# A change to a kernel

A Trainium2 kernel in raw Bass. Each change is traced through the code before it is run; then its result is given, and at the end why.

## The inputs

From the reference program:

~~~python
D_MODEL = 1024
BATCH = 1
SEQ = 256
DEPTH = 2
DEC_BATCH = 8
DEC_SEQ = 4
PAST_LEN = 1024
PAGE_SIZE = 128
N_EVEN = (DEPTH + 1) // 2
N_ODD = DEPTH // 2
D_FF = 2816
EPS = 1e-6
H_A = 8
DH_A = 64
H_IDX = 16
D_IDX = 64
TOPK_MAX = 256
IDX_Q_BLOCK = 64
H_B = 8
DH_B = 64
R_DECAY = 64
R_AAA = 64
R_GATE = 128
D_B_IN = 3 * H_B * DH_B + R_DECAY + R_AAA + R_GATE
LNX_EPS = 64e-5
H_C = 4
DK_C = 64
DV_C = 128
ROPE_BASE = 10000.0
H_D = 4
DK_D = 64
DV_D = 128
CONV_W = 4
CHUNK = 64
D_AB_IN = 3 * H_A * DH_A + H_IDX * D_IDX + D_IDX + H_IDX + D_B_IN
D_AB_OUT = H_A * DH_A + H_B * DH_B
D_CD_IN = 2 * H_C * DK_C + 2 * H_C * DV_C + 2 * H_D * DK_D + 2 * H_D * DV_D + 2 * H_D
D_CD_OUT = H_C * DV_C + H_D * DV_D
kernel_name = 'hybrid_dsa_rwkv7_retnet_mlstm_step'
F32 = jnp.float32
~~~

The reference program's inputs, by name, type and shape:

~~~text
x_prompt: float32 [1, 256, 1024]
x_sample: float32 [8, 4, 1024]
cache_k: float32 [1, 80, 128, 8, 64]
cache_v: float32 [1, 80, 128, 8, 64]
cache_kidx: float32 [1, 80, 128, 64]
state_rwkv: float32 [1, 8, 8, 64, 64]
state_shift: float32 [1, 8, 1792]
state_ret: float32 [1, 8, 4, 64, 128]
state_mlstm_C: float32 [1, 8, 4, 128, 64]
state_mlstm_n: float32 [1, 8, 4, 64]
state_mlstm_m: float32 [1, 8, 4]
state_conv: float32 [1, 8, 3, 512]
page_table: int32 [8, 8]
norm_g: float32 [2, 6, 1024]
ffn_wg: float32 [2, 2, 1024, 2816]
ffn_wu: float32 [2, 2, 1024, 2816]
ffn_wd: float32 [2, 2, 2816, 1024]
ab_w_in: float32 [1, 1024, 4432]
ab_w_out: float32 [1, 1024, 1024]
kidx_g: float32 [1, 64]
rwkv_mu: float32 [1, 1792]
rwkv_w0: float32 [1, 512]
rwkv_w2: float32 [1, 64, 512]
rwkv_a0: float32 [1, 512]
rwkv_a2: float32 [1, 64, 512]
rwkv_g2: float32 [1, 128, 512]
rwkv_kk: float32 [1, 512]
rwkv_ka: float32 [1, 512]
rwkv_rk: float32 [1, 8, 64]
rwkv_lnx_g: float32 [1, 512]
rwkv_lnx_b: float32 [1, 512]
cd_w_in: float32 [1, 1024, 3080]
cd_w_out: float32 [1, 1024, 1024]
ret_gn: float32 [1, 4, 128]
conv_w: float32 [1, 4, 512]
conv_b: float32 [1, 512]
mlstm_if_b: float32 [1, 2, 4]
mlstm_gn: float32 [1, 4, 128]
~~~

## The kernel

This version passes the check below. Parts that the changes do not touch are left out, as marked.

~~~python
from contextlib import ExitStack
import numpy as np
import concourse.bass as bass
from concourse import mybir
F32 = mybir.dt.float32
I32 = mybir.dt.int32
ALU = mybir.AluOpType
ACT = mybir.ActivationFunctionType
AX_X = mybir.AxisListType.X
P = 128
D_MODEL, D_FF = 1024, 2816
KT = D_MODEL // P
FT = D_FF // P
TP = 256
NB, TS = 8, 4
NS = NB * TS
NT = TP + NS
# ... lines 18 to 35 left out
        sb, sem = self.sb, self.sem
# ... lines 37 to 81 left out
    def sb(self, name, shape, dt=F32, ctx=None):
        return self.place(name, shape, dt, ctx)[0]
# ... lines 84 to 338 left out
def tile(a, n):
    return a[:, n] if isinstance(n, int) else a[:, bass.ds(n, 1)].rearrange("p a t -> p (a t)")
# ... lines 341 to 350 left out
        def sb(n, shape, dt=F32):
            return c.sb(f"{n}{f}", shape, dt, ctx=ctx)
# ... lines 353 to 493 left out
    def one(u, i=0):
# ... lines 495 to 497 left out
        for half in range(2):
# ... lines 499 to 546 left out
        mm = pe.matmul(c.banks[7][0:n, i:i + 1], c.rstd[0:1, t0:t0 + n], c.ones[0:1, 0:1], start=True, stop=True)
# ... lines 548 to 592 left out
CH = 5
L = 64
# ... lines 595 to 598 left out
def rwkv_stage(c, z, vtok, ymix):
    nc = c.nc
    c.limit = nc.sbuf_top
    S = {}
    for n in ("mix_loaded", "par_loaded", "state_loaded", "shift_ready", "mixed", "lora_in", "lora_sum", "lora_out", "ld_done", "cum_done", "w_done",
# ... lines 604 to 606 left out
              "i0_sum", "i0_out", "ub_done", "ss_sum", "ss_out", "mean_sum", "yc_done", "yc_sq", "var_sum", "var_sd", "var_rows", "var_all", "yn_done", "zeroed"):
        S[n] = c.stage_sem(n + "_rk")
    with ExitStack() as ctx:
        def sb(n, shape):
            return c.sb(n + "_rk", shape, ctx=ctx)
# ... lines 612 to 644 left out
        rows8 = xflat[0:8, (CH + 1) * HP * L:(CH + 1) * HP * L + NT]
        I0 = xflat[:, (CH + 2) * HP * L:(CH + 3) * HP * L].rearrange("p (h a n) -> p h a n", h=HP, a=2)
        block = ctx.enter_context(nc.Block())
        B = c.banks
# ... lines 649 to 652 left out
        def half(q):
            return slice(q * 64, q * 64 + 64)
# ... lines 655 to 677 left out
        def _(dve):
# ... lines 679 to 698 left out
            dve.tensor_scalar(rows8, B[4][0:8, 0:NT], 1e-24, None, ALU.max).then_inc(S["kk_max"], 1)
# ... lines 700 to 706 left out
            dve.reciprocal(rows8, rows8).then_inc(S["kk_rows"], 1)
# ... lines 708 to 807 left out
            dve.wait_ge(S["mean_sum"], HP)
            for h in range(HP):
                dve.scalar_tensor_tensor(e2[:, h], B[h][:, 0:NT], -1.0 / 64, yT[:, h], ALU.mult, ALU.add).then_inc(S["yc_done"], 1)
            dve.wait_ge(S["var_sd"], 1)
            dve.reciprocal(rows8, rows8).then_inc(S["var_rows"], 1)
            for h in range(HP):
                dve.wait_ge(S["var_all"], h + 1)
# ... lines 815 to 822 left out
        def _(act):
# ... lines 824 to 839 left out
            act.activation(rows8, rows8, ACT.Sqrt).then_inc(S["kk_sd"], 1)
# ... lines 841 to 877 left out
            for h in range(HP):
                act.wait_ge(S["yc_done"], h + 1)
                act.activation(f2[:, h], e2[:, h], ACT.Square).then_inc(S["yc_sq"], 1)
            act.wait_ge(S["var_sum"], 1)
            act.activation(rows8, B[4][0:8, 0:NT], ACT.Sqrt, scale=1.0 / 64, bias=c.eps[0:8, 3:4]).then_inc(S["var_sd"], 1)
        @block.tensor
        def _(pe):
# ... lines 885 to 899 left out
            for h in range(HP):
                pe.matmul(B[4 + h][:, 0:NT], pair_rows[:, h], rows8, start=True, stop=True).then_inc(S["kk_all"], 1)
# ... lines 902 to 1042 left out
            for h in range(HP):
                pe.matmul(B[h][:, 0:NT], c.half_ones[:, :], yT[:, h], start=True, stop=True).then_inc(S["mean_sum"], 1)
            pe.wait_ge(S["ss_out"], HP)
            for h in range(HP):
                pe.wait_ge(S["yc_sq"], h + 1)
                mm = pe.matmul(B[4][0:8, 0:NT], pair_cols[:, h], f2[:, h], start=(h == 0), stop=(h == HP - 1))
            mm.then_inc(S["var_sum"], 1)
            pe.wait_ge(S["var_rows"], 1)
            for h in range(HP):
                pe.matmul(B[4 + h][:, 0:NT], pair_rows[:, h], rows8, start=True, stop=True).then_inc(S["var_all"], 1)
# ... lines 1053 to 1069 left out
def dsa_stage(c, z, vtok, ymix, idx):
    nc = c.nc
    c.limit = nc.sbuf_top
    S = {n: c.stage_sem(n + "_ds") for n in (
        "par_loaded", "ki_sq", "ki_sum", "ki_sd", "ki_done", "wi_sum", "wi_done", "qi_done", "qz_zero", "qz_done",
        "ip_sum", "ip_rel", "ip_acc", "is_sum", "is_rel", "is_used", "is_out",
        "tp_max", "tp_rep", "mp_done", "q_moved", "ts_max", "ts_rep", "ms_done",
        "sp_sum", "ri_done", "nb_done", "sp_exp", "pn_done", "pt_sum", "pt_out", "op_sum", "op_out",
        "ks_sum", "ks_out", "mb_sum", "mb_done", "ss_nb", "ss_exp", "ss_norm", "st_sum", "st_out", "pv_sum", "pv_out", "kv_used")}
    kv_landed = [c.stage_sem(f"kv_landed{i}") for i in range(6)]
    with ExitStack() as ctx:
        def sb(n, shape, dt=F32):
            return c.sb(n + "_ds", shape, dt, ctx=ctx)
# ... lines 1083 to 1131 left out
        B = c.banks
        q, k, qz_src, ki = z[:, 0:4], z[:, 4:8], z[:, 8:16], z[:, 30]
        def half(u):
            return slice(u * 64, u * 64 + 64)
# ... lines 1136 to 1192 left out
        def _(pe):
# ... lines 1194 to 1200 left out
            for u in range(16):
                t, j, p_ = u // 8, (u // 2) % 4, u % 2
                if u >= 4:
                    pe.wait_ge(S["ip_rel"], u - 3)
                for e in range(2):
                    mm = pe.matmul(B[2 + u % 4][:, e * TP:(e + 1) * TP], qz_src[half(p_), 2 * j + e, t * P:(t + 1) * P], ki[half(p_), 0:TP],
# ... lines 1207 to 1248 left out
            def values(h):
                hp, p_ = h // 2, h % 2
# ... lines 1251 to 1253 left out
                if p_ == 0 and hp >= 1:
                    pe.wait_ge(S["op_out"], hp)
                for kt in range(2):
                    mm = pe.matmul(B[4][half(p_), 0:TP], vtok[:, kt, h * 64:h * 64 + 64], pt[:, h % 2, kt], start=(kt == 0), stop=(kt == 1))
# ... lines 1258 to 1396 left out
        def _(dve):
# ... lines 1398 to 1408 left out
            for p_ in range(2):
                last = dve.tensor_copy(qi[half(p_), :, p_], qz_src[half(p_), :, TP:NT].rearrange("p h (b t) -> p b h t", t=TS))
# ... lines 1411 to 1413 left out
            for u in range(16):
                t, j, p_ = u // 8, (u // 2) % 4, u % 2
                dve.wait_ge(S["ip_rel"], u + 1)
                for e in range(2):
                    h = 2 * (2 * j + e) + p_
# ... lines 1419 to 1439 left out
            for h in range(HP):
                for p_ in range(2):
                    last = dve.tensor_copy(qz[half(p_), :, h, (2 * h + p_) * TS:(2 * h + p_) * TS + TS],
                                           q[half(p_), h, TP:NT].rearrange("p (b t) -> p b t", t=TS))
# ... lines 1444 to 1553 left out
        for half in range(2):
# ... lines 1555 to 1567 left out
                if i < 2:
                    act.wait_ge(v_sum, 2 * w + i + 1)
                else:
                    act.wait_ge(c.pair_done, first + npairs + 2 * w + 2)
                act.activation(vtok[0:n, 3 * w + i], c.banks[4 + i][0:n, :], ACT.Copy, scale=rt[0:n, i:i + 1]).then_inc(v_done, 1)
    def vector(dve):
        project_dve(c, dve, z, z_done, npairs, npairs + AHEAD, first, pre)
        for u in range(npairs + AHEAD, npairs + 5):
            split_pair(c, dve, first, u)
        dve.wait_ge(c.pair_done, first + 13)
        for half in range(2):
            dve.tensor_tensor(z[:, 16 + half], c.banks[half][:, 0:NT], c.rstd[:, :], ALU.mult)
    c.pairs += npairs + 5
    return Stage(sync, tensor, scalar, vector)
SEQ = TP + TS - 1
ST_COLS = 384
EXT = 3 + TP
class CdParams:
    def __init__(self, c, ctx):
        def sb(n, shape, src=None):
            t = c.sb(n + "_cm", shape, ctx=ctx)
            self.loads.append((t, src or n))
            return t
        self.loads = []
        self.loaded = c.stage_sem("cd_params_loaded")
        self.par = sb("par", [P, 8 + 4 * 5 + 2], "cd_par")
        self.ifb = sb("ifb", [4, 2])
        self.cs = sb("cs", [P, 2, NT])
        self.rot = sb("rot", [P, P])
        self.dmask, self.dms = sb("dmask", [P, 4, TP]), sb("dms", [NS, 4, NS])
# ... lines 1598 to 1605 stand in the diff
        self.bm = sb("bm", [NS, NB])
        self.convT = sb("convT", [P, 4, NB, 3])
        self.n = len(self.loads)
    def load(self, c, eng):
        for t, src in self.loads:
            eng.dma_start(t[:], c.ins[src]).then_inc(self.loaded, 16)
def cd_mix_stage(c, z, vtok, ymix, params):
    nc = c.nc
    c.limit = nc.sbuf_top
    S = {n: c.sem(n + "_cm") for n in (
        "n_loaded", "rs_loaded", "c_loaded", "rot_sum", "rope_done", "qdec_done", "ext_pad", "conv_out", "conv_done", "silu_done",
# ... lines 1617 to 1623 stand in the diff
        p_ = params
        par, ifb, cs, rot, dmask, dms, gq, wS, lmask, lms = p_.par, p_.ifb, p_.cs, p_.rot, p_.dmask, p_.dms, p_.gq, p_.wS, p_.lmask, p_.lms
        head_cols, head_rows, sel, selq, rows, m0, bm, convT = p_.head_cols, p_.head_rows, p_.sel, p_.selq, p_.rows, p_.m0, p_.bm, p_.convT
        gn, tap, g4 = par[:, 0:8], par[:, 8:28].rearrange("p (a i) -> p a i", i=5), par[:, 28:30]
        spare = c.ring[:, :].rearrange("p s a k m -> p (s a k m)")
        rs0 = spare[:, 0:2048].rearrange("p (b h e) -> p b h e", b=NB, h=2)
        c0t = spare[:, 2048:4096].rearrange("p (b h e) -> p b h e", b=NB, h=2)
        c0 = spare[:, 4096:6144].rearrange("p (b h d) -> p b h d", b=NB, h=4)
        ext = spare[:, 6144:6144 + 4 * 315].rearrange("p (a n) -> p a n", a=4)
        spare2 = c.down[:, :].rearrange("p s k m -> p (s k m)")
        scT = spare2[:, 0:8 * ST_COLS].rearrange("p (h n) -> p h n", h=8)
        E = spare2[:, 8 * ST_COLS:12 * ST_COLS].rearrange("p (h n) -> p h n", h=4)
        n0 = spare2[0:NB, 5376:5632]
        n0t = sb("n0t", [P, NB, 2])
        tmp = sb("tmp", [P, 2, NT])
        qdec, qsc, qn = sb("qdec", [P, 2, NS]), sb("qsc", [P, 2, NS]), sb("qn", [P, 2, NS])
# ... lines 1640 to 1648 stand in the diff
        kw, kws = sb("kw", [P, 3, 256]), sb("kws", [P, 3, 256])
        wt = sb("wt", [P, 3, 4])
        guT = sb("guT", [P, 3, 4])
# ... lines 1652 to 1659 stand in the diff
        rows8 = hd[0:8, :]
        rsp = spare2[:, 4608:4864].rearrange("p (h e) -> p h e", h=2)
        csp = spare2[:, 4864:5120].rearrange("p (h d) -> p h d", h=4)
        nsp = spare2[0:1, 5120:5376]
        block = ctx.enter_context(nc.Block())
        B = c.banks
        vc, vd = vtok[:, 0:3], vtok[:, 3:6]
        Q, K, GC, OG = z[:, 0:2], z[:, 2:4], z[:, 4:8], z[:, 12:16]
        def half(u):
            return slice(u * 64, u * 64 + 64)
        def seqs_(ap):
            return ap.rearrange("p (b t) -> p b t", t=TS)
        def seqs(ap):
            return ap[..., TP:NT].rearrange("p (b t) -> p b t", t=TS)
        @block.sync
        def _(sp):
            for dst, src in ((n0[:, :], "n0"), (n0t[:, :, :], "n0t")):
                sp.dma_start(dst, c.ins[src]).then_inc(S["n_loaded"], 16)
            sp.dma_start(rs0, c.ins["rs0"]).then_inc(S["rs_loaded"], 16)
            sp.dma_start(c0t, c.ins["c0t"]).then_inc(S["c_loaded"], 16)
            sp.dma_start(c0, c.ins["c0"]).then_inc(S["c_loaded"], 16)
            sp.wait_ge(S["conv_out"], 2)
            c.store(sp, c.outs["conv"], clast[:, :, :])
            sp.wait_ge(S["gate_arg"], 1)
            c.store(sp, c.outs["m"], mnew[:, :])
            sp.wait_ge(S["rp_out"], 1)
            c.store(sp, c.outs["ret_p"], rsp[:, :, :])
            sp.wait_ge(S["rn_out"], 4)
            c.store(sp, c.outs["ret_s"], rs0)
            sp.wait_ge(S["cp_out"], 1)
            c.store(sp, c.outs["C_p"], csp[:, :, :])
            sp.wait_ge(S["cn_out"], 4)
            c.store(sp, c.outs["C_s"], c0)
            sp.wait_ge(S["n_out"], 2)
            c.store(sp, c.outs["n_p"], nsp[:, :])
            c.store(sp, c.outs["n_s"], n0[:, :])
# ... lines 1696 to 1702 stand in the diff
                c.link(dve, "dve", ins)
            dve.wait_ge(params.loaded, 16 * params.n)
            ln(dve.tensor_scalar(gx, z[0:4, 17], ifb[:, 1:2], None, ALU.add))
            ln(dve.tensor_scalar(gn_, gx, -1.0, None, ALU.mult))
            dve.tensor_tensor(ge, gx, gn_, ALU.min).then_inc(S["gate_x"], 1)
            dve.tensor_scalar(gx, gx, 0.0, None, ALU.min)
            dve.tensor_scalar(gu, z[0:4, 16], ifb[:, 0:1], None, ALU.add)
            for i in range(4):
                dve.wait_ge(S["rot_sum"], i + 1)
                dve.tensor_tensor(tmp[:, 0], z[:, i], cs[:, 0], ALU.mult)
                ln(dve.tensor_tensor(tmp[:, 1], B[i][:, 0:NT], cs[:, 1], ALU.mult))
                dve.tensor_tensor(z[:, i], tmp[:, 0], tmp[:, 1], ALU.add).then_inc(S["rope_done"], 1)
                dve.wait_ge(S["rope_done"], i + 1)
            dve.tensor_tensor(qdec[:, :, :], Q[:, :, TP:NT], gq[:, :, :], ALU.mult).then_inc(S["qdec_done"], 1)
            dve.wait_ge(S["gate_ln"], 1)
            ln(dve.tensor_tensor(gx, gx, ge, ALU.subtract))
# ... lines 1719 to 1724 stand in the diff
            dve.tensor_scalar(negM[:, :], gM, -1.0, None, ALU.mult)
            dve.tensor_tensor(seqs(gsc), m0[:, 1:].rearrange("p (b a) -> p b a", a=1).to_broadcast([4, NB, TS]), seqs(gM), ALU.subtract)
            ln(dve.tensor_tensor(gem, gb, gM, ALU.add))
            dve.tensor_scalar(gws[:, 0:TP], gu[:, 0:TP], gM[:, TP - 1:TP], None, ALU.subtract)
            dve.tensor_tensor(seqs(gws), seqs(gu), gM[:, SEQ::TS].rearrange("p (b a) -> p b a", a=1).to_broadcast([4, NB, TS]), ALU.subtract)
            dve.tensor_tensor(car[:, :], m0[:, 1:], gM[:, SEQ::TS], ALU.subtract)
            dve.tensor_copy(mnew[:, 0:1], gem[:, TP - 1:TP])
            dve.tensor_copy(mnew[:, 1:], gem[:, SEQ::TS]).then_inc(S["gate_arg"], 1)
            for h in range(4):
                dve.wait_ge(S["s_sum"], h + 1)
                dve.tensor_tensor(scT[:, h, 0:TP], B[h][:, 0:TP], dmask[:, h], ALU.mult)
# ... lines 1736 to 1741 stand in the diff
                                         wS[0:n, i].rearrange("p (h a) -> p h a", a=1).to_broadcast([n, 4, 64]), ALU.mult)
            last.then_inc(S["kt_out"], 1)
            dve.wait_ge(S["gut_sum"], 1)
            dve.tensor_copy(guT[:, 0:2], B[7][:, 0:8].rearrange("p (i h) -> p i h", i=2))
            ln(dve.tensor_copy(guT[0:NS, 2], B[7][0:NS, 8:12]))
            for h in range(4):
                dve.wait_ge(S["m_sum"], h + 1)
                bk = B[6 + h % 2]
                dve.scalar_tensor_tensor(E[:, h, 0:TP], bk[:, 0:TP], guT[:, 0, h:h + 1], lmask[:, :], ALU.add, ALU.min)
                dve.scalar_tensor_tensor(E[:, h, TP:ST_COLS], bk[:, P:TP], guT[:, 1, h:h + 1], lmask[:, 0:P], ALU.add, ALU.min)
                dve.scalar_tensor_tensor(Es[:, h], bk[0:NS, TP:NT], guT[0:NS, 2, h:h + 1], lms[:, :], ALU.add, ALU.min).then_inc(S["e_arg"], 1)
            def ret_values(hp):
                if hp:
                    dve.wait_ge(S["rn_sum"], 1)
                for p_ in range(2):
                    h = 2 * hp + p_
                    last = dve.tensor_tensor(VB[:, p_], vc[0:NS, 2, h * P:h * P + P].rearrange("p (a e) -> p a e", a=1).to_broadcast([NS, NB, P]),
                                             bm[:, :].rearrange("p (b a) -> p b a", a=1).to_broadcast([NS, NB, P]), ALU.mult)
                last.then_inc(S["vb_done"], 1)
            def ret_update(hp):
                dve.wait_ge(S["rn_sum"], hp + 1)
                for m in range(2):
                    dve.scalar_tensor_tensor(rs0[:, 4 * m:4 * m + 4, hp], rs0[:, 4 * m:4 * m + 4, hp], g4[:, hp:hp + 1],
                                             B[6 + m][:, :].rearrange("p (b e) -> p b e", b=4), ALU.mult, ALU.add).then_inc(S["rn_out"], 1)
            def weigh_scores(h):
                dve.wait_ge(S["e_exp"], h + 1)
                dve.wait_ge(S["qk_sum"], h + 1)
                bk = B[4 + h % 2]
                dve.scalar_tensor_tensor(scT[:, 4 + h], bk[:, 0:ST_COLS], 0.125, E[:, h], ALU.mult, ALU.mult)
# ... lines 1771 to 1815 left out
            for h in range(4):
# ... lines 1817 to 1819 left out
                ln(dve.scalar_tensor_tensor(hd[:, :], B[bn + 1][:, 0:NT], -1.0, emj[:, h], ALU.mult, ALU.max))
                ln(dve.tensor_tensor(hd[:, :], B[bn + 1][:, 0:NT], hd[:, :], ALU.max))
                ln(dve.reciprocal(hr[:, :], hd[:, :]))
                dve.tensor_tensor(hN[:, 4 + h], B[bn][:, 0:NT], hr[:, :], ALU.mult).then_inc(S["h_done"], 1)
            dve.wait_ge(S["kd_out"], 1)
            for h in range(4):
                last = dve.tensor_tensor(KB[:, h], kws[0:NS, 2, h * 64:h * 64 + 64].rearrange("p (a d) -> p a d", a=1).to_broadcast([NS, NB, 64]),
                                         bm[:, :].rearrange("p (b a) -> p b a", a=1).to_broadcast([NS, NB, 64]), ALU.mult)
                last.then_inc(S["kb_done"], 1)
            for h in range(4):
                dve.wait_ge(S["car_out"], 1)
                ln(dve.tensor_tensor(c0[:, :, h], c0[:, :, h], carp[:, h].rearrange("p (b a) -> p b a", a=1).to_broadcast([P, NB, 64]), ALU.mult))
                dve.wait_ge(S["cn_sum"], h + 1)
# ... lines 1833 to 1837 left out
            for h in range(8):
                dve.wait_ge(S["mean_sum"], h + 1)
                dve.scalar_tensor_tensor(yc[:, h], B[h % 4][:, 0:NT], -1.0 / P, hN[:, h], ALU.mult, ALU.add).then_inc(S["yc_done"], 1)
            dve.wait_ge(S["var_sd"], 1)
            dve.reciprocal(rows8, rows8).then_inc(S["var_rows"], 1)
            for h in range(8):
                dve.wait_ge(S["var_all"], h + 1)
                dve.scalar_tensor_tensor(yc[:, h], yc[:, h], gn[:, h:h + 1], B[4 + h % 4][:, 0:NT], ALU.mult, ALU.mult).then_inc(S["var_used"], 1)
                dve.wait_ge(S["var_used"], h + 1)
                if h == 0:
                    dve.wait_ge(S["gates_done"], 8)
# ... lines 1849 to 1851 left out
        def _(act):
# ... lines 1853 to 1857 left out
            act.activation(gws, gws, ACT.Exp)
            act.activation(car[:, :], car[:, :], ACT.Exp).then_inc(S["gate_exp"], 1)
            for h in range(4):
                act.wait_ge(S["e_arg"], h + 1)
                act.activation(E[:, h], E[:, h], ACT.Exp)
                act.activation(Es[:, h], Es[:, h], ACT.Exp).then_inc(S["e_exp"], 1)
            for h in range(4):
                act.activation(ymix[:, h], GC[:, h], ACT.Silu).then_inc(S["gates_done"], 1)
            for h in range(4):
                act.wait_ge(S["y_sum"], h + 1)
                act.activation(hN[:, h], B[h][:, 0:NT], ACT.Copy).then_inc(S["y_out"], 1)
            act.wait_ge(S["rp_sum"], 1)
            act.activation(rsp[:, :, :], B[4][:, 0:256].rearrange("p (h e) -> p h e", h=2), ACT.Copy).then_inc(S["rp_out"], 1)
            act.wait_ge(S["conv_done"], 1)
            for a in range(4):
                act.activation(qk[:, a], cacc[:, a], ACT.Silu).then_inc(S["silu_done"], 1)
            for h in range(4):
                act.wait_ge(S["emj_sum"], h + 1)
                act.activation(emj[:, h], B[h][:, 0:NT], ACT.Exp, scale=-1.0).then_inc(S["emj_out"], 1)
            for h in range(4):
                act.activation(ymix[:, 4 + h], OG[:, h], ACT.Sigmoid).then_inc(S["gates_done"], 1)
            act.wait_ge(S["car_sum"], 1)
            act.activation(carp[:, :, :], B[5][:, 0:4 * NB].rearrange("p (h b) -> p h b", h=4), ACT.Copy)
            act.activation(carb[:, :], B[5][0:NB, 64:68], ACT.Copy).then_inc(S["car_out"], 1)
            act.wait_ge(S["cp_sum"], 1)
            act.activation(csp[:, :, :], B[6][:, 0:256].rearrange("p (h d) -> p h d", h=4), ACT.Copy).then_inc(S["cp_out"], 1)
            act.wait_ge(S["n_sum"], 1)
            act.wait_ge(S["n_out"], 1)
            act.activation(nsp[:, :], B[7][0:1, 256:512], ACT.Copy).then_inc(S["n_out"], 1)
            for h in range(8):
# ... lines 1888 to 1893 stand in the diff
            sg_ = dict(skip_group_check=True)
            pe.wait_ge(params.loaded, 16 * params.n)
            for i in range(4):
                pe.matmul(B[i][:, 0:NT], rot[:, :], z[:, i], start=True, stop=True).then_inc(S["rot_sum"], 1)
            BLOCKS = ((0, TP, 0, P), (TP, P, P, P), (ST_COLS, NS, TP, NS))
            pe.wait_ge(S["rope_done"], 4)
            for hp in range(2):
                for o, w, s0, n in BLOCKS:
                    for p_ in range(2):
                        mm = pe.matmul(B[2 * hp + p_][0:n, o:o + w], K[half(p_), hp, s0:s0 + n], Q[half(p_), hp, s0:s0 + w], start=True, stop=True)
                        if s0 == TP:
                            mm.then_inc(S["s_sum"], 1)
            for i, (t0, n) in enumerate(TOK):
                for hp in range(2):
                    o = (i % 2) * 256 + hp * P
                    mm = pe.transpose(B[4 + i // 2][0:n, o:o + P], K[:, hp, t0:t0 + n], c.ident[:, :])
            mm.then_inc(S["kt_sum"], 1)
            pe.wait_ge(S["gate_arg"], 1)
            for i, (t0, n) in enumerate(TOK):
                mm = pe.matmul(B[7][0:n, 4 * i:4 * i + 4], gu[:, t0:t0 + n], c.ident[0:4, 0:4], start=True, stop=True)
            mm.then_inc(S["gut_sum"], 1)
# ... lines 1915 to 1921 stand in the diff
                pe.wait_ge(S["s_out"], 2 * hp + 2)
                two = (2 * hp, 2 * hp + 1)
                v_ = {h: vc[:, :, h * P:h * P + P] for h in two}
                for h in two:
                    pe.matmul(B[h][:, 0:TP], v_[h][:, 0], scT[:, h, 0:TP], start=True, stop=False, **sg_)
                    pe.matmul(B[h][:, P:TP], v_[h][:, 1], scT[:, h, TP:ST_COLS], start=False, stop=True, **sg_)
                for h in two:
                    pe.matmul(B[h][:, TP:NT], v_[h][0:NS, 2], scs[:, h], start=False, stop=False, **sg_)
                for b in range(NB):
                    o = TP + b * TS
                    for h in two:
                        mm = pe.matmul(B[h][:, o:o + TS], rs0[half(h % 2), b, hp], qdec[half(h % 2), hp, b * TS:b * TS + TS], start=False, stop=True, **sg_)
                mm.then_inc(S["y_sum"], 2)
            pe.wait_ge(S["kt_out"], 1)
            for h in range(4):
                hf, hp = half(h % 2), h // 2
                for i in range(2):
                    mm = pe.matmul(B[4][hf, hp * P:hp * P + P], kw[:, i, h * 64:h * 64 + 64], vc[:, i, h * P:h * P + P], start=(i == 0), stop=(i == 1))
            mm.then_inc(S["rp_sum"], 1)
            pe.wait_ge(S["e_arg"], 4)
            def ret_states(hp):
                pe.wait_ge(S["vb_done"], hp + 1)
                if hp:
                    pe.wait_ge(S["rn_out"], 2)
# ... lines 1946 to 1953 stand in the diff
                    pe.wait_ge(S["a_done"], 2)
                for o, w, s0, n in BLOCKS:
                    for p_ in range(2):
                        mm = pe.matmul(B[4 + p_][0:n, o:o + w], qk[half(p_), 2 + hp, s0:s0 + n], qk[half(p_), hp, s0:s0 + w], start=True, stop=True)
                        if s0 == TP:
                            mm.then_inc(S["qk_sum"], 1)
            ret_states(0)
            pe.wait_ge(S["silu_done"], 4)
            pe.wait_ge(S["rp_out"], 1)
            query_keys(0)
            ret_states(1)
            query_keys(1)
            pe.wait_ge(S["rn_out"], 4)
            pe.wait_ge(S["gate_exp"], 1)
            for hp in range(2):
                mm = pe.matmul(B[6][:, hp * NS:hp * NS + NS], selq[:, hp], gsc[:, TP:NT], start=True, stop=True)
            mm.then_inc(S["sq_sum"], 1)
            for i, (t0, n) in enumerate(TOK):
                mm = pe.matmul(B[7][0:n, 4 * i:4 * i + 4], gws[:, t0:t0 + n], c.ident[0:4, 0:4], start=True, stop=True)
# ... lines 1973 to 1979 stand in the diff
                    o = (i % 2) * 256 + hp * P
                    mm = pe.transpose(B[4 + i // 2][0:n, o:o + P], qk[:, 2 + hp, t0:t0 + n], c.ident[:, :])
            mm.then_inc(S["kd_sum"], 1)
            pe.wait_ge(S["qsc_done"], 1)
            pe.wait_ge(S["c_loaded"], 32)
            pe.wait_ge(S["emj_out"], 4)
            for hp in range(2):
                two = (2 * hp, 2 * hp + 1)
                if hp:
                    pe.wait_ge(S["h_done"], 2)
                sides = []
                for h in two:
                    v_ = vd[:, :, h * P:h * P + P]
                    sides += [(h, 2 * (h % 2), v_[:, 0], v_[:, 1], v_[0:NS, 2]), (h, 2 * (h % 2) + 1, c.ones[:, :], c.ones[:, :], c.ones[0:NS, :])]
                for h, bn, l0, l1, l2 in sides:
                    pe.matmul(B[bn][:, 0:TP], l0, scT[:, 4 + h, 0:TP], start=True, stop=False, **sg_)
                    pe.matmul(B[bn][:, P:TP], l1, scT[:, 4 + h, TP:ST_COLS], start=False, stop=True, **sg_)
                for h, bn, l0, l1, l2 in sides:
                    pe.matmul(B[bn][:, TP:NT], l2, scs[:, 4 + h], start=False, stop=False, **sg_)
                for b in range(NB):
                    o = TP + b * TS
                    for h in two:
                        pe.matmul(B[2 * (h % 2)][:, o:o + TS], c0t[half(h % 2), b, hp], qsc[half(h % 2), hp, b * TS:b * TS + TS], start=False, stop=True, **sg_)
# ... lines 2003 to 2008 stand in the diff
            mm.then_inc(S["cp_sum"], 1)
            pe.matmul(B[7][0:NB, 0:256], bm[:, :], kws[0:NS, 2], start=True, stop=True)
            for i in range(2):
# ... lines 2012 to 2018 stand in the diff
                pe.wait_ge(S["kb_done"], h + 1)
                if h == 0:
# ... lines 2021 to 2027 stand in the diff
                    pe.wait_ge(S["yc_done"], h - 3)
                pe.matmul(B[h % 4][:, 0:NT], c.ones[:, :], hN[:, h], start=True, stop=True).then_inc(S["mean_sum"], 1)
            pe.wait_ge(S["cp_out"], 1)
            pe.wait_ge(S["n_out"], 2)
            pe.wait_ge(S["cn_out"], 4)
            for h in range(8):
                pe.wait_ge(S["yc_sq"], h + 1)
                mm = pe.matmul(B[4][0:8, 0:NT], head_cols[:, h], ysq[:, h], start=(h == 0), stop=(h == 7))
            mm.then_inc(S["var_sum"], 1)
            pe.wait_ge(S["var_rows"], 1)
# ... lines 2038 to 2044 stand in the diff
    ymix_high, ymix_split = c.sem(f"ymix_high_{name}"), c.sem(f"ymix_split_{name}")
    first = c.pairs
    with ExitStack() as ctx:
        y2 = c.sb(f"y2_{name}", [P, 2, NT], ctx=ctx)
        yg = c.sb(f"yg_{name}", [P, KT, NT], ctx=ctx)
        ysq = c.sb(f"ysq_{name}", [P, NT], ctx=ctx)
        tail = Tail(c, name, yg, ysq[:, :], y2[:, (KT - 1) % 2], 1.0, next_gain, ctx)
    def sync(sp):
        send_pairs(c, sp, c.ins["w_" + name], 0, 4)
        for u in range(RING + 1):
            prefetch(sp, u)
    def tensor(pe):
        for n in range(KT):
            s = (first + n // 2) % RING
            if n % 2 == 0:
                pe.wait_ge(c.pair_split, first + n // 2 + 1)
            if n >= 2:
                pe.wait_ge(y_done, y0 + n - 1)
            for k in range(KT):
                if n == 0:
                    pe.wait_ge(ymix_split, k + 1)
                mm = three_products(pe, c.banks[4 + n % 2][:, 0:NT], c.whi[:, s, n % 2, k], c.ring_lo[:, s, n % 2, k], c.xhi[:, k], ymix_lo[:, k],
                                    k == 0, k == KT - 1)
            mm.then_inc(*((c.pair_done, 1) if n % 2 else (out_sum, 1)))
        tail.pe(pe, ysq_added, y_squared, y0, c.banks[6])
        tail.pe_between(pe, ymix_lo[:, KT - 1, 0:P], ymix_lo[:, KT - 1])
    def scalar(act):
        for k in range(KT):
            act_mask(act, c.xhi[:, k], ymix[:, k]).then_inc(ymix_high, 1)
# ... lines 2074 to 2159 left out
def lay_out_rwkv(m, i):
# ... lines 2161 to 2163 left out
    cols = np.concatenate([q, k, qi, zb, ki, ki, wi, np.zeros((D_MODEL, 112), np.float32)], 1)
# ... lines 2165 to 2173 left out
    seg = np.ones(NT, np.float32)
# ... lines 2175 to 2178 left out
    same = (s_ < NS) & (t < NS) & (s_ // TS == t // TS)
    g = [np.concatenate([(s_ < t) & x, (s_ <= t) & x], 1) for x in (np.ones((L, L), bool), same)]
    m["gmask"] = np.tile(np.stack(g, 1), (2, 1, 1)).astype(np.float32)
    m["amask"] = np.tile(np.stack([(t < s_), (t < s_) & same], 1), (2, 1, 1)).astype(np.float32)
    m["bmask"] = np.tile((s_ < NS) & (s_ // TS == np.arange(NB)[None]), (2, 1)).astype(np.float32)
    m["id2"] = np.tile(np.eye(L, dtype=np.float32), (2, 1))
def lay_out_dsa(m, i):
# ... lines 2186 to 2192 left out
    m["cmask"] = np.ascontiguousarray(np.where(s <= t, 0, NEG).astype(np.float32).reshape(2, P, TP).transpose(1, 0, 2))
    t, s = np.arange(NS)[:, None], np.arange(NS)[None]
    m["nmask32"] = np.where((s <= t) & (s // TS == t // TS), 0, NEG).astype(np.float32)
    m["nmask"] = np.concatenate([m["nmask32"].reshape(NS, 4, 8).transpose(1, 0, 2).reshape(P, 8), 1.0 - 2.0 * (np.arange(P)[:, None] // NS % 2)], 1).astype(np.float32)
    row = np.arange(P)
    b2, par, hp, tt = row // 64, row // 32 % 2, row // 4 % 8, row % 4
    m["esel"] = (np.arange(16)[:, None] == 2 * hp + par).astype(np.float32)
    col = np.arange(NS)
    m["wmask"] = np.stack([(col[None] == ((2 * g + b2) * TS + tt)[:, None]) / 32 for g in range(4)], 1).astype(np.float32)
    m["bsel"] = np.stack([(col[:, None] == ((4 * g + row // 32) * TS + row % 4)[None]) for g in range(2)], 1).astype(np.float32)
def lay_out_cd(m, i):
    w = i["cd_w_in"][0]
    qc, kc, vc, gc, qkd, vd, ig, fg, og = np.split(w, np.cumsum([256, 256, 512, 512, 512, 512, 4, 4]), axis=1)
    pad = np.zeros((D_MODEL, P - 4), np.float32)
    def values(v):
        return v.reshape(KT, P, 512).transpose(1, 0, 2).reshape(P, 2, 2048).transpose(1, 0, 2)
    m["w_cd"] = np.concatenate([pairs(columns(np.concatenate([qc, kc, gc, qkd, og], 1))), values(vc), values(vd),
                                pairs(columns(np.concatenate([ig, pad, fg, pad], 1)))])
    m["w_ab_out"] = pairs(columns(i["ab_w_out"][0]))
    m["w_cd_out"] = pairs(columns(i["cd_w_out"][0]))
    gamma = 1.0 - np.exp2(-5.0 - np.arange(4))
    lg = np.log1p(-np.exp2(-5.0 - np.arange(4, dtype=np.float64)))
    par, hrow = np.arange(P) // 64, np.arange(4)
    g4 = np.exp(TS * lg[2 * np.arange(2)[None] + par[:, None]]).astype(np.float32)
    taps = np.concatenate([i["conv_w"][0].reshape(4, 4, P).transpose(2, 1, 0), i["conv_b"][0].reshape(4, P).T[:, :, None]], 2)
    m["cd_par"] = np.ascontiguousarray(np.concatenate([i["ret_gn"][0].T, i["mlstm_gn"][0].T, taps.reshape(P, 20), g4], 1))
    m["ifb"] = np.ascontiguousarray(i["mlstm_if_b"][0].T)
    pos = np.concatenate([np.arange(TP), np.tile(PAST + np.arange(TS), NB)]).astype(np.float32)
    inv = (np.float32(10000.0) ** (-np.arange(32, dtype=np.float32) / np.float32(32))).astype(np.float32)
    ang = (pos[None] * inv[np.arange(P) % 32][:, None]).astype(np.float32).astype(np.float64)
    m["cs"] = np.stack([np.cos(ang), np.sin(ang)], 1).astype(np.float32)
    r = np.zeros((P, P), np.float32)
    for o in range(P):
        r[o + 32 if o % 64 < 32 else o - 32, o] = -1 if o % 64 < 32 else 1
    m["rot"] = r
    s, j = np.arange(P)[:, None, None], np.arange(TP)[None, None]
    m["dmask"] = np.where(j >= s, np.exp(np.maximum(j - s, 0) * lg[None, :, None]) / 8, 0).astype(np.float32)
    s, j = np.arange(NS)[:, None, None], np.arange(NS)[None, None]
    m["dms"] = np.where((j >= s) & (j // TS == s // TS), np.exp(np.maximum(j - s, 0) * lg[None, :, None]) / 8, 0).astype(np.float32)
    m["gq"] = np.exp((np.arange(NS) % TS + 1)[None, None] * lg[2 * np.arange(2)[None] + par[:, None]][:, :, None]).astype(np.float32)
    last = np.concatenate([TP - 1 - np.arange(TP), np.tile(TS - 1 - np.arange(TS), P // TS)]).reshape(3, P).T
    m["wS"] = (np.exp(last[:, :, None] * lg[None, None]) / 8).astype(np.float32)
    s, j = np.arange(P)[:, None], np.arange(TP)[None]
# ... lines 2236 to 2242 stand in the diff
    seg[TP::TS] = 0
    m["rows"] = np.tile(np.stack([seg, np.where(seg == 0, NEG, 0).astype(np.float32)]), (4, 1, 1)).astype(np.float32)
    m["m0"] = np.concatenate([np.zeros((4, 1), np.float32), i["state_mlstm_m"][0].T], 1)
    m["bm"] = (np.arange(NS)[:, None] // TS == np.arange(NB)[None]).astype(np.float32)
    m["convT"] = np.ascontiguousarray(i["state_conv"][0].reshape(NB, 3, 4, P).transpose(3, 2, 0, 1))
    m["n0"] = i["state_mlstm_n"][0].reshape(NB, 256)
    m["n0t"] = np.ascontiguousarray(i["state_mlstm_n"][0].reshape(NB, 2, P).transpose(2, 0, 1))
    m["rs0"] = np.ascontiguousarray(i["state_ret"][0].reshape(NB, 2, P, P).transpose(2, 0, 1, 3))
    C = i["state_mlstm_C"][0]
    m["c0"] = np.ascontiguousarray(C.transpose(2, 0, 1, 3))
    m["c0t"] = np.ascontiguousarray(C.reshape(NB, 2, 2, P, 64).transpose(2, 4, 0, 1, 3).reshape(P, NB, 2, P))
def lay_out(i):
    m = {}
    x = np.concatenate([i["x_prompt"].reshape(TP, D_MODEL), i["x_sample"].reshape(NS, D_MODEL)])
    m["x"] = feature_major(x)
    m["gains"] = np.ascontiguousarray(i["norm_g"].reshape(12, KT, P).transpose(2, 0, 1))
    m["ident"] = np.eye(P, dtype=np.float32)
    m["ones"] = np.ones((P, P), np.float32)
    m["half_ones"] = np.kron(np.eye(2, dtype=np.float32), np.ones((64, 64), np.float32))
# ... lines 2262 to 2268 stand in the diff
    m["w_gu"] = np.stack([np.stack([columns(wg[f]), columns(wu[f])], 2).reshape(FT, P, 2 * KT * P) for f in range(4)])
    m["w_down"] = np.stack([wd[f].reshape(FT, P, KT, P).transpose(2, 1, 0, 3).reshape(KT, P, 2, DK * P)
                            .transpose(0, 2, 1, 3).reshape(2 * KT, P, DK * P) for f in range(4)])
    lay_out_rwkv(m, i)
    lay_out_dsa(m, i)
    lay_out_cd(m, i)
    return m
OUT_SHAPES = {"y": (P, KT, NT), "k": (P, 4, NT), "v_p": (P, 2, 512), "v_s": (NS, 512), "kidx": (64, NT), "shift": (P, 14, 1 + NB),
              "rwkv_p": (P, 4, 64), "rwkv_s": (P, NB, 4, 64), "ret_p": (P, 2, P), "ret_s": (P, NB, 2, P), "C_p": (P, 4, 64),
              "C_s": (P, NB, 4, 64), "n_p": (1, 256), "n_s": (NB, 256), "m": (4, 1 + NB), "conv": (P, 4, 3 * (1 + NB))}
def unpack(r):
    def token_major(a):
        return a.transpose(2, 1, 0).reshape(a.shape[2], -1)
    y, k, kidx = token_major(r["y"]), token_major(r["k"]), r["kidx"].T
    shift = token_major(r["shift"])
    v_p = r["v_p"].transpose(1, 0, 2)
    conv = r["conv"].transpose(2, 1, 0).reshape(1 + NB, 3, 512)
    m = r["m"].T
    prompt = (k[:TP].reshape(1, 1, TP, 8, 64), v_p.reshape(1, 1, TP, 8, 64), kidx[:TP].reshape(1, 1, TP, 64),
              r["rwkv_p"].reshape(2, 64, 4, 64).transpose(2, 0, 3, 1).reshape(1, 1, 8, 64, 64), shift[:1][None],
              r["ret_p"].reshape(2, 64, 2, P).transpose(2, 0, 1, 3).reshape(1, 1, 4, 64, P), r["C_p"].transpose(1, 0, 2)[None, None],
              r["n_p"].reshape(1, 1, 4, 64), m[:1][None], conv[:1][None])
    sample = (k[TP:].reshape(1, NB, TS, 8, 64), r["v_s"].reshape(1, NB, TS, 8, 64), kidx[TP:].reshape(1, NB, TS, 64),
              r["rwkv_s"].reshape(2, 64, NB, 4, 64).transpose(2, 3, 0, 4, 1).reshape(1, NB, 8, 64, 64), shift[1:][None],
              r["ret_s"].reshape(2, 64, NB, 2, P).transpose(2, 3, 0, 1, 4).reshape(1, NB, 4, 64, P),
              r["C_s"].transpose(1, 2, 0, 3)[None], r["n_s"].reshape(1, NB, 4, 64), m[1:][None], conv[1:][None])
    out = (y[:TP].reshape(1, TP, D_MODEL), y[TP:].reshape(NB, TS, D_MODEL)) + prompt + sample
    return tuple(np.ascontiguousarray(a) for a in out)
def kernel(**inputs):
    import concourse.bacc as _bacc
# ... lines 2299 to 2302 left out
    ins = {name: nc.dram_tensor(f"in_{name}", a.shape, _mybir.dt.from_np(a.dtype), kind="ExternalInput").ap()
           for name, a in laid.items()}
    outs = {name: nc.dram_tensor(f"out_{name}", shape, _mybir.dt.float32, kind="ExternalOutput").ap()
# ... lines 2306 to 2309 left out
~~~

## The check

Each version is built for the chip and then run in the instruction-level simulator with its race detector on. The run must end, and the outputs must be finite and agree with the reference within bounds. A version can fail by a data race, a semaphore race, a deadlock, NaN or inf, wrong values, a read of memory that it has not written, or a refusal by the build. The simulator fills memory that was never written with NaN and refuses most reads of bytes that still belong to an earlier tile. The race detector takes semaphore waits and drains, with what follows from them, as order. Queue order serves between TensorE's matmuls and transposes, except in the row-tile case below; on another engine it does not order a compute instruction's write after an earlier compute instruction's read, whatever the distance. It also counts as data races, when nothing orders them, two engines on one PSUM bank and 32-partition quadrant, reads included; two matmuls from different row tiles of one tiling mode into one bank and quadrant; and two Pool instructions in which different Q7 cores both read or both write the same 16 partitions, the cores being counted from each operand's start partition. A wait on an engine's compute instruction covers its earlier compute instructions. Most reads of SBUF or PSUM bytes last written under another tensor's name are refused, padding included.

## Change 1, to the kernel above

~~~diff
--- before.py
+++ after.py
@@ -1598,8 +1598,8 @@
         self.gq = sb("gq", [P, 2, NS])
         self.wS = sb("wS", [P, 3, 4])
         self.lmask, self.lms = sb("lmask", [P, TP]), sb("lms", [NS, NS])
-        self.head_cols, self.head_rows = sb("head_cols", [P, 8, 8]), sb("head_rows", [8, 8, P])
-        self.sel = sb("sel", [4, 4, P])
+        self.head_cols, self.head_rows = sb("head_cols", [P, 8, 8]), sb("head_rows", [P, 8, P])
+        self.sel = sb("sel", [P, 4, P])
         self.selq = sb("selq", [4, 2, P])
         self.rows = sb("rows", [4, 2, NT])
         self.m0 = sb("m0", [4, 1 + NB])
@@ -1617,7 +1617,7 @@
         "gate_x", "gate_e", "gate_ln", "gate_arg", "gate_exp", "m_done", "s_sum", "s_out", "kt_sum", "kt_out", "y_sum", "y_out", "rp_sum", "rp_out",
         "vb_done", "rn_sum", "rn_out", "gut_sum", "m_sum", "e_arg", "e_exp", "qk_sum", "a_done", "emj_sum", "emj_out", "sq_sum", "qsc_done", "car_sum", "car_out",
         "wt_sum", "wt_out", "kd_sum", "kd_out", "num_sum", "h_done", "cp_sum", "cp_out", "kb_done", "cn_sum", "cn_out", "n_sum", "n_out",
-        "mean_sum", "yc_done", "yc_sq", "var_sum", "var_sd", "var_rows", "var_all", "var_used", "gates_done")}
+        "mean_sum", "yc_done", "yc_sq", "var_sum", "var_sd", "var_rows", "var_all", "var_used", "gates_done", "padded")}
     with ExitStack() as ctx:
         def sb(n, shape, dt=F32):
             return c.sb(n + "_cm", shape, dt, ctx=ctx)
@@ -1640,9 +1640,11 @@
         cacc = sb("cacc", [P, 4, NT])
         qk = sb("qk", [P, 4, NT])
         clast = sb("clast", [P, 4, 3 * (1 + NB)])
-        g = sb("g", [4, 9, NT])
+        g_rows = sb("g", [P, 9, NT])
+        g, gem_rows = g_rows[0:4], g_rows[:, 7]
         gx, gn_, ge, gb, gu, gM, gsc, gem, gws = (g[:, j] for j in range(9))
-        negM = sb("negM", [4, NT])
+        negM_rows = sb("negM", [P, NT])
+        negM = negM_rows[0:4]
         car, mnew = sb("car", [4, NB]), sb("mnew", [4, 1 + NB])
         scs = sb("scs", [NS, 8, NS])
         Es = sb("Es", [NS, 4, NS])
@@ -1652,8 +1654,9 @@
         emj = sb("emj", [P, 4, NT])
         carp = sb("carp", [P, 4, NB])
         carb = sb("carb", [NB, 4])
-        VB = sb("VB", [NS, 2, NB, P])
-        KB = sb("KB", [NS, 4, NB, 64])
+        VB_rows = sb("VB", [P, 2, NB, P])
+        KB_rows = sb("KB", [P, 4, NB, 64])
+        VB, KB = VB_rows[0:NS], KB_rows[0:NS]
         hN = c.xscratch
         hd, hr = sb("hd", [P, NT]), sb("hr", [P, NT])
         yc, ysq = c.xscratch2, sb("ysq", [P, 8, NT])
@@ -1696,7 +1699,16 @@
             stores_done(c, sp)
         @block.gpsimd
         def _(pool):
+            for pad in (negM_rows[:, :], gem_rows, VB_rows[:, :, :, :], kw[:, 2], KB_rows[:, :, :, :]):
+                pool.memset(pad, 0.0).then_inc(S["padded"], 1)
+            pool.wait_ge(S["padded"], 5)
+            pool.memset(vd[NS:64, 2], 0.0).then_inc(S["padded"], 1)
+            pool.wait_ge(S["padded"], 6)
+            pool.memset(vd[64:P, 2], 0.0).then_inc(S["padded"], 1)
+            pool.wait_ge(S["padded"], 7)
             pool.memset(ext[:, :, 0:3], 0.0).then_inc(S["ext_pad"], 1)
+            pool.wait_ge(S["h_done"], 4)
+            pool.memset(hd[:, :], 0.0).then_inc(S["padded"], 1)
         @block.vector
         def _(dve):
             def ln(ins):
@@ -1719,6 +1731,7 @@
             ln(dve.tensor_tensor_scan(gb, rows[:, 0], gx, 0.0, ALU.mult, ALU.add))
             ln(dve.tensor_tensor(gu, gu, gb, ALU.subtract))
             ln(dve.tensor_copy(gn_, gu))
+            dve.wait_ge(S["padded"], 2)
             dve.tensor_scalar(gn_[:, 0:1], gu[:, 0:1], 0.0, None, ALU.max)
             ln(dve.tensor_tensor(gn_[:, TP:NT:TS], gu[:, TP:NT:TS], m0[:, 1:], ALU.max))
             ln(dve.tensor_tensor_scan(gM, rows[:, 1], gn_, 0.0, ALU.add, ALU.max))
@@ -1736,6 +1749,7 @@
                 dve.tensor_tensor(scT[:, h, TP:ST_COLS], B[h][:, TP:ST_COLS], dmask[:, h, 0:P], ALU.mult)
                 dve.tensor_tensor(scs[:, h], B[h][0:NS, ST_COLS:ST_COLS + NS], dms[:, h], ALU.mult).then_inc(S["s_out"], 1)
             dve.wait_ge(S["kt_sum"], 1)
+            dve.wait_ge(S["padded"], 5)
             for i, (t0, n) in enumerate(TOK):
                 last = dve.tensor_tensor(kw[0:n, i].rearrange("p (h d) -> p h d", h=4),
                                          B[4 + i // 2][0:n, (i % 2) * 256:(i % 2) * 256 + 256].rearrange("p (h d) -> p h d", h=4),
@@ -1888,6 +1902,7 @@
                 act.wait_ge(S["yc_done"], h + 1)
                 act.activation(ysq[:, h], yc[:, h], ACT.Square).then_inc(S["yc_sq"], 1)
             act.wait_ge(S["var_sum"], 1)
+            act.wait_ge(S["padded"], 8)
             act.activation(rows8, B[4][0:8, 0:NT], ACT.Sqrt, scale=1.0 / P, bias=c.eps[0:8, 2:3]).then_inc(S["var_sd"], 1)
         @block.tensor
         def _(pe):
@@ -1915,7 +1930,7 @@
             for h in range(4):
                 if h >= 1:
                     pe.wait_ge(S["e_arg"], max(h - 1, 1))
-                pe.matmul(B[6 + h % 2][:, 0:NT], sel[:, h], negM[:, :], start=True, stop=True).then_inc(S["m_sum"], 1)
+                pe.matmul(B[6 + h % 2][:, 0:NT], sel[:, h], negM_rows[:, :], start=True, stop=True).then_inc(S["m_sum"], 1)
             pe.wait_ge(S["qdec_done"], 1)
             pe.wait_ge(S["rs_loaded"], 16)
             for hp in range(2):
@@ -1946,8 +1961,8 @@
                 for m in range(2):
                     for p_ in range(2):
                         h = 2 * hp + p_
-                        mm = pe.matmul(B[6 + m][half(p_), :], kw[0:NS, 2, h * 64:h * 64 + 64],
-                                       VB[:, p_, 4 * m:4 * m + 4].rearrange("p b e -> p (b e)"), start=True, stop=True)
+                        mm = pe.matmul(B[6 + m][half(p_), :], kw[:, 2, h * 64:h * 64 + 64],
+                                       VB_rows[:, p_, 4 * m:4 * m + 4].rearrange("p b e -> p (b e)"), start=True, stop=True)
                 mm.then_inc(S["rn_sum"], 1)
             def query_keys(hp):
                 if hp:
@@ -1973,7 +1988,7 @@
             mm.then_inc(S["wt_sum"], 1)
             for h in range(4):
                 pe.wait_ge(S["y_out"], h + 1)
-                pe.matmul(B[h][:, 0:NT], sel[:, h], gem, start=True, stop=True).then_inc(S["emj_sum"], 1)
+                pe.matmul(B[h][:, 0:NT], sel[:, h], gem_rows, start=True, stop=True).then_inc(S["emj_sum"], 1)
             pe.wait_ge(S["a_done"], 4)
             for i, (t0, n) in enumerate(TOK):
                 for hp in range(2):
@@ -2003,6 +2018,7 @@
                 for h in two:
                     pe.matmul(B[2 * (h % 2) + 1][:, TP:NT], c.ones[half(h % 2), :], qn[half(h % 2), hp], start=False, stop=True, **sg_).then_inc(S["num_sum"], 1)
             pe.wait_ge(S["kd_out"], 1)
+            pe.wait_ge(S["padded"], 7)
             for h in range(4):
                 for i in range(2):
                     mm = pe.matmul(B[6][:, h * 64:h * 64 + 64], vd[:, i, h * P:h * P + P], kws[:, i, h * 64:h * 64 + 64], start=(i == 0), stop=(i == 1))
@@ -2012,7 +2028,7 @@
                 mm = pe.matmul(B[7][0:1, 256:512], c.ones[:, 0:1], kws[:, i], start=(i == 0), stop=(i == 1))
             mm.then_inc(S["n_sum"], 1)
             for h in range(4):
-                mm = pe.matmul(B[5][:, h * NB:h * NB + NB], sel[:, h], car[:, :], start=True, stop=True)
+                mm = pe.matmul(B[5][:, h * NB:h * NB + NB], sel[0:4, h], car[:, :], start=True, stop=True)
             mm = pe.matmul(B[5][0:NB, 64:68], car[:, :], c.ident[0:4, 0:4], start=True, stop=True)
             mm.then_inc(S["car_sum"], 1)
             for h in range(4):
@@ -2021,7 +2037,7 @@
                     pe.wait_ge(S["car_out"], 1)
                 if h >= 2:
                     pe.wait_ge(S["cn_out"], h - 1)
-                pe.matmul(B[4 + h % 2][:, :], vd[0:NS, 2, h * P:h * P + P], KB[:, h].rearrange("p b d -> p (b d)"), start=True, stop=True).then_inc(S["cn_sum"], 1)
+                pe.matmul(B[4 + h % 2][:, :], vd[:, 2, h * P:h * P + P], KB_rows[:, h].rearrange("p b d -> p (b d)"), start=True, stop=True).then_inc(S["cn_sum"], 1)
             pe.wait_ge(S["h_done"], 4)
             for h in range(8):
                 if h >= 4:
@@ -2038,7 +2054,7 @@
             for h in range(8):
                 if h >= 4:
                     pe.wait_ge(S["var_used"], h - 3)
-                pe.matmul(B[4 + h % 4][:, 0:NT], head_rows[:, h], rows8, start=True, stop=True).then_inc(S["var_all"], 1)
+                pe.matmul(B[4 + h % 4][:, 0:NT], head_rows[:, h], hd[:, :], start=True, stop=True).then_inc(S["var_all"], 1)
 def out_stage(c, name, ymix, ymix_lo, gain, next_gain, prefetch):
     out_sum, y_done, y_squared, ysq_added = c.sem(f"out_sum_{name}"), c.y_done, c.y_squared, c.ysq_added
     y0, y1 = KT * c.tails, (KT - 1) * c.tails
@@ -2236,7 +2252,7 @@
     m["lmask"] = np.where(j >= s, 0, NEG).astype(np.float32)
     s, j = np.arange(NS)[:, None], np.arange(NS)[None]
     m["lms"] = np.where((j >= s) & (j // TS == s // TS), 0, NEG).astype(np.float32)
-    m["sel"] = np.tile(np.eye(4, dtype=np.float32)[:, :, None], (1, 1, P))
+    m["sel"] = np.tile(np.eye(P, 4, dtype=np.float32)[:, :, None], (1, 1, P))
     m["selq"] = (hrow[:, None, None] == (2 * np.arange(2)[:, None] + par[None])[None]).astype(np.float32)
     seg = np.ones(NT, np.float32)
     seg[0] = 0
@@ -2262,7 +2278,7 @@
     q = np.arange(P) // 64
     pair = (np.arange(8)[:, None, None] == 2 * np.arange(4)[:, None] + q[None]).astype(np.float32)
     m["pair_rows"], m["pair_cols"] = pair, np.ascontiguousarray(pair.transpose(2, 1, 0))
-    m["head_rows"] = np.tile(np.eye(8, dtype=np.float32)[:, :, None], (1, 1, P))
+    m["head_rows"] = np.tile(np.eye(P, 8, dtype=np.float32)[:, :, None], (1, 1, P))
     m["head_cols"] = np.tile(np.eye(8, dtype=np.float32)[None], (P, 1, 1))
     m["eps"] = np.tile(np.array([EPS, 4 * EPS, 1e-5, 64e-5], np.float32), (P, 1))
     wg, wu, wd = (i[k].reshape((4,) + i[k].shape[2:]) for k in ("ffn_wg", "ffn_wu", "ffn_wd"))
~~~

### Trace

1. Hunks in order.
- `CdParams`: `head_rows` goes from [8, 8, P] to [P, 8, P], `sel` from [4, 4, P] to [P, 4, P].
- `S`: new semaphore `padded`.
- `g` and `negM` get 128 partitions; `gem_rows = g_rows[:, 7]`; `negM`, `g` become views of rows 0 to 3.
- `VB`, `KB` get 128 partitions, with 32-row views.
- Pool: seven new memsets before the `ext` one, one of `hd` after.
- DVE waits `padded` 2 and 5; ACT waits 8; PE waits 7.
- PE operands of the `m_sum`, `rn_sum`, `emj_sum`, `cn_sum`, `var_all` matmuls grow to 128 rows; `car` takes `sel[0:4, h]`.
- `lay_out`: `sel` and `head_rows` from `np.eye(P, 4)` and `np.eye(P, 8)`.

2. Do host arrays match the tiles? `np.eye(P, 4)[:, :, None]` tiled by (1, 1, P) is (128, 4, 128), and `np.eye(P, 8)` gives (128, 8, 128). The DRAM tensors take `a.shape`. Rows from 4, or from 8, are zero. The load loop still counts `self.n` entries, so `16 * params.n` stays right. Free bytes per partition do not grow: 8·128·4 and 4·128·4 as before, and the same for `g`, `negM`, `VB`, `KB`. An allocation of few partitions takes its bytes on all 128 anyway, so no space is lost.

3. Is `gem` slot 7? The order is gx 0, gn_ 1, ge 2, gb 3, gu 4, gM 5, gsc 6, gem 7, gws 8. Yes, so the memset leaves the other eight slots alone.

4. Count `padded`. The loop gives negM 1, gem 2, VB 3, kw[:, 2] 4, KB 5. Then `vd[NS:64, 2]` 6, `vd[64:P, 2]` 7, and `hd` 8. Only Pool increments it, and a wait on an engine's compute instruction covers its earlier compute instructions, so 2 means negM and gem, 5 means all five, 7 includes both `vd` parts, 8 includes `hd`. The constants 2, 5, 7, 8 agree with their uses. No other engine can fill the count.

5. Pool cores. The first five memsets start at partition 0, so core k writes 16k onward. `vd[NS:64, 2]` starts at 32: counted from the start partition, cores 0 and 1 write 32 to 63, which cores 2 and 3 wrote before. Is there a wait? `pool.wait_ge(S["padded"], 5)` stands between. `vd[64:P, 2]` puts cores 0 to 3 on 64 to 127, against cores 4 to 7 earlier, ordered by 5 and then 6. `ext` returns to start 0 after `padded` 7. The `hd` memset also starts at 0, so its cores match those of `ext`. The Trainium skill's GPSIMD page says that consecutive Pool instructions are no barrier between cores; here each change of start has a wait on the producer. Start partitions 32 with 32 rows and 64 with 64 rows stay inside quadrant-sized spans, and all operands are SBUF.

6. `negM` and `gem`. DVE runs `dve.wait_ge(S["padded"], 2)` before the scan that makes gM, and both `negM` and `gem` are written after it. The zero therefore cannot land after the data. PE reads `negM_rows` after `pe.wait_ge(S["gate_arg"], 1)`, whose increment is on DVE behind that wait, so the memset is ordered for PE too. `gem_rows` is read later on PE. Rows 4 to 127 are zero on both operands, hence no NaN times zero. Banks 6 and 7 (`m_sum`) and 0 to 3 (`emj_sum`) keep their waits `e_arg` and `y_out`.

7. `kw` and `VB`. For the last trip i = 2 with n = 32, DVE writes `kw[0:32, 2]` after `padded` 5. `ret_values` writes `VB` rows 0 to 31; its calls are left out, but `VB` is written at the earliest when `vc`, `bm` are there. Could `ret_values(0)` be called before the `padded` 5 wait? The function is defined after that wait in the same body, and Python cannot call it earlier. PE reads `kw[:, 2, ...]` (128 × 64) and `VB_rows` (128 × 512) after `vb_done`, incremented behind the wait. Output is 64 partitions at 0 or 64 and 512 columns, one bank. For hp = 1, rewriting `VB` waits for `rn_sum`; rows 32 on stay zero. The row tile of both p_ is now the full array, so no two row tiles meet in banks 6 and 7.

8. `KB` and `vd`. `KB[:, h]` is written on DVE after `kd_out`, behind `padded` 5. PE reads `KB_rows[:, h]` after `kb_done` h + 1. Stationary `vd[:, 2, h*P:...]` needs rows 32 to 127 of `vtok` slot 5: the projection's ACT writes `vtok[0:n, 3 * w + i]`, n being 32 for i = 2, so only the memsets write those rows, under vtok's own name. PE's `pe.wait_ge(S["padded"], 7)` precedes. Rows 0 to 31 are outside both memsets, so the values survive. The earlier stages' DSA reads printed use `vtok[:, kt]` with kt 0 and 1. Sizes: 128 × 128 and 128 × 512, legal.

9. `hd`. DVE in the h loop writes `hd` twice, then `hr` reads it, and the `hN` product carries `h_done`. Pool waits 4, which covers the last trip's `reciprocal`. Do later accesses precede the memset? `rows8 = hd[0:8, :]` is next written by ACT, after `act.wait_ge(S["padded"], 8)`. Then `var_sd`, DVE reciprocal on rows 0 to 7 only, `var_rows`, PE. PE's read of `hd[:, :]` thus follows the memset through ACT and DVE. The reciprocal never touches the zero rows, so no infinity arises.

10. Deadlock? Pool's first seven memsets depend on nothing but Pool. Its last wait is `h_done` 4, fed by DVE from PE banks; PE waits only `padded` 7 there, and ACT waits for 8 only after `var_sum`, which comes after `h_done` 4 in PE's program. The chain has no cycle. `ext_pad` now comes later, but nothing before it waits on it inside Pool.

11. `car`. `sel[0:4, h]` against `car` [4, NB] keeps four rows on both sides, as needed since `car` has no padding. Bank 5 outputs are as before, released by `car_out` before h = 1 of `cn_sum`.

12. Fresh bytes: Pool now writes new stage tensors at the block's start, where earlier stages' tensors may have lived. The lines that separate stages (`place`, the block ends) are left out, so their ordering cannot be read here. Nothing printed shows an access that overlaps. The total of semaphores with one more is likewise not visible.

13. Weighing: every widened operand has a writer for its padding, zero on the other side, and an ordering chain. The riskiest new access is PE's read of `vd[:, 2]` rows 32 to 127, closed by `pe.wait_ge(S["padded"], 7)`, together with the Pool core shift, closed by the waits at 5, 6 and 7. What remains is unseen stage ordering and the semaphore total. The forecast is a pass.

Verdict before the run: it passes the check (chance of passing: 86 in 100).

### Result

The version passed the check. It also gave the right result on a Trainium2 chip.

## Why change 1 passed

A near version failed with a data race:

~~~text
RaceCondition: Serialization hazard (Pool instruction with Q7 core 2 writing SBUF partitions 32-47 then Pool instruction with Q7 core 0 writing SBUF partitions 32-47): the earlier instruction is Pool instruction #221 and engine Pool is only synchronized with Pool instructions through #216 when the current instruction issues; two Q7 cores both reading, or both writing, the same 16 SBUF partitions at the same time can corrupt data and hang the Pool engine (seen on trn2 hardware). Make the Pool engine wait for the earlier instruction's completion before it issues the current one.
Earlier instruction:
[cut]
~~~

From that version to this one:

~~~diff
--- before.py
+++ after.py
@@ -1700,6 +1700,11 @@
         @block.gpsimd
         def _(pool):
-            for pad in (negM_rows[:, :], gem_rows, VB_rows[:, :, :, :], kw[:, 2], KB_rows[:, :, :, :], vd[NS:64, 2], vd[64:P, 2]):
+            for pad in (negM_rows[:, :], gem_rows, VB_rows[:, :, :, :], kw[:, 2], KB_rows[:, :, :, :]):
                 pool.memset(pad, 0.0).then_inc(S["padded"], 1)
+            pool.wait_ge(S["padded"], 5)
+            pool.memset(vd[NS:64, 2], 0.0).then_inc(S["padded"], 1)
+            pool.wait_ge(S["padded"], 6)
+            pool.memset(vd[64:P, 2], 0.0).then_inc(S["padded"], 1)
+            pool.wait_ge(S["padded"], 7)
             pool.memset(ext[:, :, 0:3], 0.0).then_inc(S["ext_pad"], 1)
             pool.wait_ge(S["h_done"], 4)
~~~

The version holds because each change of start partition in Pool's memsets is preceded by a wait. The change's `vd[NS:64, 2]` begins at partition 32. Counted from the operand's start partition, as the check says, core 0 then writes 32-47 and core 1 writes 48-63, partitions that cores 2 and 3 serve in a memset starting at 0.

The near version put both `vd` slices in the one loop with no wait. Its message names core 2, then core 0, both writing 32-47: the earlier instruction is #221, with Pool synchronized only through #216. The later one is `vd[NS:64, 2]`, the only memset of the loop in which core 0 serves 32-47; the earlier one is likely the `KB_rows` memset, since the rest of the message is cut. Their bytes differ; the shared 16 partitions make the hazard.

Here `pool.wait_ge(S["padded"], 5)` stands before that slice. `pool.wait_ge(S["padded"], 7)` stands before the return to start 0 at `ext`, where cores 4 to 7 meet what cores 0 to 3 of `vd[64:P, 2]` wrote. The rule comes from the check and the message; the Trainium skill's GPSIMD page agrees that consecutive Pool instructions are no barrier between the cores.

The widened matmuls hold too: `padded` waits put the memsets' zeros under the new rows before PE reads them, and the new rows of `sel` and `head_rows` arrive as zeros from the host.

The trace in hindsight. The forecast was right. Step 5 decided it: it moved the cores with the start partition and found the waits at 5, 6 and 7.

Step 5 has one false phrase: the starts "stay inside quadrant-sized spans". `vd[64:P, 2]` covers 64 partitions, two quadrants of 32. Nothing rested on it.

Step 12 left stage separation and the semaphore total open, on left-out lines; the pass settles both for the simulator, and the separate chip run gave the right result. Step 8 took 32 for the last token block from left-out lines.

To carry over. When Pool memsets of one run begin at different start partitions, work out which Q7 core serves each group of 16 partitions in each memset, and look for a completion wait wherever that core changes, even if the bytes are disjoint.
